# A change to a kernel

A Trainium2 kernel in raw Bass. Each change is traced through the code before it is run; then its result is given, and at the end why.

## The inputs

From the reference program:

~~~python
D_MODEL = 1024
BATCH = 1
SEQ = 512
DEPTH = 2
F32 = jnp.float32
N_MIXERS = 4
N_META = 16
EXPAND = 2
D_INNER = EXPAND * D_MODEL
RMS_EPS = 1e-6
LN_EPS = 1e-5
ROPE_THETA = 10000.0
Q_BLOCK = 128
HY_SHORT = 3
HY_EMB = 33
HY_BANDS = (HY_EMB - 1) // 2
HY_HIDDEN = 64
HY_SHORT_DECAY_PCT = 0.3
HY_LONG_DECAY_PCT = 1.5
HY_DECAY_TARGET = 1e-2
HY_FILTER_EPS = 1e-6
DA_HEAD_DIM = 64
DA_V_DIM = 2 * DA_HEAD_DIM
DA_HEADS = D_INNER // DA_V_DIM
DA_QK = DA_HEADS * 2 * DA_HEAD_DIM
DA_NORM_EPS = 1e-5
GDN_HEAD_DIM = 128
GDN_V_HEADS = D_INNER // GDN_HEAD_DIM
GDN_K_HEADS = GDN_V_HEADS // 2
GDN_QK = GDN_K_HEADS * GDN_HEAD_DIM
GDN_SHORT = 3
GDN_CHUNK = 64
CF_WIDTH = 31
N_A = (DEPTH + 3) // N_MIXERS
N_B = (DEPTH + 2) // N_MIXERS
N_C = (DEPTH + 1) // N_MIXERS
N_D = DEPTH // N_MIXERS
DEPTH_2 = 1
HEAD_DIM = 64
NEG_INF = -1e30
Q_BLOCK_2 = 64
A_HEADS = 8
IDX_HEADS = 8
IDX_DIM = 32
DSA_TOPK_MAX = 256
B_HEADS = 8
B_KV_HEADS = 2
B_GROUP = B_HEADS // B_KV_HEADS
CMP_LEN = 32
def setup_inputs(seed=0):
    out = dict(first_inputs(seed))
    for name, value in second_inputs(seed + 1).items():
        if name != "x":
            out[name + "_2"] = value
    return out
def setup_inputs(seed=0):
    import zlib
    import numpy as np
    out = dict(_drawn_inputs(seed))
    spreads = {}
    factors = {'hy_f_b1': 8.0,
     'hy_f_b2': 6.544,
     'hy_f_b3': 5.294,
     'hy_f_freq': 6.596,
     'da_subln': 3.635,
     'norm_mix_2': 4.785,
     'pe_k_2': 8.0,
     'w1_k_2': 2.672,
     'w2_k_2': 2.895,
     'pe_v_2': 3.696,
     'norm_ffn_2': 2.826,
     'b_group_2': 5.207,
     'b_expert_2': 6.355,
     'norm_final_2': 2.825}
    for name, (base, spread) in spreads.items():
        noise = np.random.default_rng([zlib.crc32(name.encode()), seed]).standard_normal(out[name].shape)
        drawn = base * np.exp(spread * noise) if base else spread * noise
        out[name] = jnp.asarray(drawn.astype(out[name].dtype))
    for name, factor in factors.items():
        out[name] = (out[name] * factor).astype(out[name].dtype)
    return out
~~~

## The kernel

This version passes the check below. Parts that the changes do not touch are left out, as marked.

~~~python
import math
import numpy as np
import concourse.bass as bass
from concourse import mybir
from contextlib import ExitStack
F32 = mybir.dt.float32
F32R = mybir.dt.float32r
I32 = mybir.dt.int32
U32 = mybir.dt.uint32
ALU = mybir.AluOpType
ACT = mybir.ActivationFunctionType
AX = mybir.AxisListType
# ... lines 13 to 17 left out
BASE = 16512
# ... lines 19 to 30 left out
    def mark(self, name, *event):
        return self.step(name, event, 1)
    def land(self, name, *event):
        return self.step(name, event, 16)
# ... lines 35 to 45 left out
    def wait_ge(self, name, *event):
        self.until(name, self.signals.reached(name, event))
# ... lines 48 to 54 left out
    def then_inc(self, handle, by):
        return self
# ... lines 57 to 66 left out
def hi_part(e, hi, src, scale=1.0):
    return e.activation(hi, src, ACT.Copy, bias=0.0, scale=scale)
def lo_part(e, lo, src, hi):
    return e.tensor_tensor(lo, src, hi.bitcast(F32), ALU.subtract)
# ... lines 71 to 85 left out
def build(nc, stack, I, C, out):
    S = Signals()
    mark, land = S.mark, S.land
    def sb(name, shape, dt, at):
        return nc.alloc_sbuf_tensor_at(name, shape, dt, offset=at, align_bytes=16)
# ... lines 91 to 163 left out
    RING = BASE
# ... lines 165 to 226 left out
    def scalar_weights(e, w, last):
        for i in each_chunk("scalar", last):
# ... lines 229 to 243 left out
            hi_part(e, split_of(i)[0], raw_of(i)).then_inc(*mark("w.hi", i))
    def lo_weights(e, w, engine, last):
        for i in each_chunk(engine, last):
            if lo_by(i)[0] == f"w.lo.{engine}":
# ... lines 248 to 253 left out
                lo_part(e, lo, raw_of(i), hi).then_inc(*mark(*lo_by(i)))
    at = RING + 8192 * 7
    HN = at
    hn_h, hn_l = (sb(n, [128, 8, T], F32R, HN + 16896 * i) for i, n in enumerate(("hn_h", "hn_l")))
    at += 2 * 16896
    HT = at
# ... lines 260 to 262 left out
    ones = sb("ones", [128, 128], F32, at + 512)
    identr = sb("identr", [128, 128], F32R, at + 1024)
    VECN = 400
    vec = sb("vec", [128, VECN], F32, at + 1536)
    at = (at + 1536 + 4 * VECN + 24 + 31) // 32 * 32
# ... lines 268 to 300 left out
    def gpsimd_inputs(e, w):
        e.memset(ident[:], 0.0).then_inc(*mark("in.pool", "zero"))
        e.memset(ones[:], 1.0).then_inc(*mark("in.pool", "ones"))
        w.wait_ge("in.pool", "zero")
# ... lines 305 to 327 left out
    def scalar_inputs(e, w):
        w.wait_ge("in.pool", "ident")
        hi_part(e, identr[:], ident[:]).then_inc(*mark("in.act", "identr"))
# ... lines 331 to 337 left out
            e.tensor_copy(vec[:, 128 * b:128 * b + n], bank[b][:, 0:n]).then_inc(*mark("in.vec", "vec", b))
# ... lines 339 to 358 left out
    def tensor_rstd(e, w, x, n, width, banks):
        half = n // 2 if n > 512 else n
        w.wait_ge("in.pool", "ones")
# ... lines 362 to 371 left out
    def scalar_norm(e, w, x, n, tmp):
        for k in range(8):
            w.wait_ge(f"{x}.vec", "scaled", k)
            hi_part(e, hn_h[:, k, 0:n], tmp[k % 2][:, 0:n]).then_inc(*mark(f"{x}.act", "hi", k))
    def vector_norm(e, w, x, src, g, n, tmp, r):
        for k in range(8):
# ... lines 378 to 382 left out
            if k % 2:
                w.wait_ge(f"{x}.act", "hi", k)
                lo_part(e, hn_l[:, k, 0:n], tmp[1][:, 0:n], hn_h[:, k, 0:n]).then_inc(*mark(f"{x}.vec", "lo", k))
    def gpsimd_norm(e, w, x, n, tmp):
        for k in range(0, 8, 2):
            w.wait_ge(f"{x}.act", "hi", k)
            lo_part(e, hn_l[:, k, 0:n], tmp[0][:, 0:n], hn_h[:, k, 0:n]).then_inc(*mark(f"{x}.pool", "lo", k))
# ... lines 390 to 438 left out
    tl_raw = sb("tl_raw", [128, 4, 256], F32, HT + 12768)
# ... lines 440 to 473 left out
        for kind, x, step in HY:
# ... lines 475 to 505 left out
    def scalar_hyena(e, w):
        last = first["hyo", 0] - 1
        for kind, x, step in HY:
            pr = pairs[step % 4]
            if kind == "net":
                w.wait_ge("hy.vec", "angle", x)
                act(e, hid0[:, 0:530], fa[:], ACT.Sin).then_inc(*mark("hy.act", "net", x))
                if x == 2:
                    first_norm_over(w)
                    w.wait_ge("hy.act", "net", 2)
                    for hi, src in hdn_pieces(slice(0, 64)):
                        hi_part(e, hi, src).then_inc(*mark("hy.act", "hdn"))
# ... lines 518 to 522 left out
            u, cc = ub[hy_nu[x] % 4], c1[hy_nu[x] % 3]
# ... lines 524 to 538 left out
            else:
# ... lines 540 to 542 left out
                act(e, halves(cc[:]), src, ACT.Identity, bias=V["b_in"][:, 48 + c:49 + c]).then_inc(*mark("hy.act", "evicted", x))
# ... lines 544 to 547 left out
            e.scalar_tensor_tensor(x, y, -c, x, ALU.mult, ALU.add).then_inc(*mark("vec"))
# ... lines 549 to 553 left out
    def vector_hyena(e, w):
        last = first["hyo", 0] - 1
        for kind, x, step in HY:
# ... lines 557 to 572 left out
            if x == (5, 1, 0):
                w.wait_ge("hy.act", "hdn")
                for (hi, src), (lo, _) in zip(hdn_pieces(slice(0, 64)), hdn_pieces(slice(64, 128))):
                    lo_part(e, lo, src, hi).then_inc(*mark("hy.vec", "hdn"))
            lo_weights(e, w, "vec", min(first["hy", j, s] + 1, last))
            u, cc = ub[hy_nu[x] % 4], c1[hy_nu[x] % 3]
            w.wait_ge("hy.act", "evicted", x)
            if s == 3:
                e.scalar_tensor_tensor(cc[:], th[h][:], 1.0, cc[:], ALU.add, ALU.mult).then_inc(*mark("hy.vec", "silu", x))
                w.wait_ge("hy.vec", "silu", x)
                e.scalar_tensor_tensor(gg[:, c, :], gg[:, c, :], 0.5, cc[:], ALU.mult, ALU.mult).then_inc(*mark("hy.vec", "done", x))
# ... lines 584 to 592 left out
    def gpsimd_hyena(e, w):
        last = first["hyo", 0] - 1
# ... lines 595 to 597 left out
        for kind, x, step in HY:
# ... lines 599 to 601 left out
            lo_weights(e, w, "pool", min(first["hy", j, s] + 1, last))
# ... lines 603 to 605 left out
    def sync_hyena(e, w):
        last = first["hyo", 0] - 1
        for j in range(8):
            if j == 0:
# ... lines 610 to 612 left out
                for d, src in [(zT, C["zT"])] + [(fw[i], I[f"hy_f_w{i + 1}"][0]) for i in range(3)]:
                    e.dma_start(d[:], src).then_inc(*land("f"))
                for i, name in enumerate(("b1", "b2", "b3", "freq")):
                    e.dma_start(fv[:, i:i + 1], I["hy_f_" + name].rearrange("a p -> p a")).then_inc(*land("f"))
            if j == 5:
# ... lines 618 to 624 stand in the diff
                sync_weights(e, w, min(first["hy", j, s] + 3, last))
    def first_norm_over(w):
        for k in range(8):
            normed(w, "n0", k)
# ... lines 629 to 632 left out
        w.wait_ge("w.done", first["hyo", 0] - 1)
    TILE, FREQ = (128, 128, 41), (128, 128, 57)
    mats_h = sb("mats_h", [128, 6, 2, 266], F32R, HN)
    mats_l = sb("mats_l", [128, 6, 2, 266], F32R, HN + 12768)
# ... lines 637 to 646 stand in the diff
    dec = sb("dec", [128, 3, 2, 256], F32, RING + 40960)
    flh = [sb(f"fl_h{i}", [128, 4, 256], F32R, RING + x) for i, x in enumerate((8192, 12288))]
    fll = [sb(f"fl_l{i}", [128, 4, 256], F32R, RING + x) for i, x in enumerate((32768, 36864))]
    flx = sb("fl_x", [128, 4, 256], F32R, RING + 49152)
    vTh = [sb(f"vT_h{i}", [128, 2, 256], F32R, RING + x) for i, x in enumerate((4096, 6144))]
    vTl = [sb(f"vT_l{i}", [128, 2, 256], F32R, RING + x) for i, x in enumerate((53248, 55296))]
    vTx = sb("vT_x", [128, 2, 256], F32R, HT + 14336)
    Y_h = sb("Y_h", [128, 5, 2, 256], F32R, HT)
    prods = sb("prods", [128, 2, 2, 256], F32, HT + 10240)
    tl_x = sb("tl_x", [128, 4, 256], F32R, PH2 + 4544)
    Y_l = sb("Y_l", [128, 4, 2, 256], F32R, PH2 + 8640)
    lf_raw = sb("lf_raw", [128, 2, 3, 3, 57], F32, PH2 + 8640)
    lb_raw = sb("lb_raw", [128, 4, 266], F32, PH2 + 12752)
# ... lines 660 to 664 left out
    fbank, vb = bank[0], [bank[1], bank[2], bank[3]]
# ... lines 666 to 668 left out
    def taken(x, i):
        return x[:, 128 * i:128 * i + TILE[i]]
    def again(x):
        return x[..., 265:311].rearrange("p (a b) -> p a b", a=2)[:, :, 0:9]
    def twice(x):
# ... lines 674 to 683 stand in the diff
        par, f = divmod(z, 2)
        return [(whole(2 * par + slot, f), par ^ slot)]
    def of_fl(z, slot):
        if z == 4:
            return [(rest(slot, EVEN), FL[slot]), (rest(slot, ODD), FL[3 - slot])]
        par, f = divmod(z, 2)
        return [(whole(2 * par + slot, f), FL[2 * par + slot])]
# ... lines 691 to 694 left out
    def sync_w4(e, w, c):
        if c:
            w.wait_ge("cv.vec", "w4", c - 1)
        for r in range(2):
            e.dma_start(w4r[64 * r:64 * r + 64], I["hy_f_w4"][0].rearrange("k (d c) -> k d c", d=2)[:, :, 256 * c:256 * c + 256]).then_inc(*land("w4", c))
    def sync_conv(e, w):
        hyena_over(w)
# ... lines 702 to 708 stand in the diff
            e.dma_start(dec[:], C["dec"][c]).then_inc(*land("dec", c))
            if c < 7:
                sync_w4(e, w, c + 1)
        n = first["hyo", 0]
        filters_over(w)
        sync_weights(e, w, n)
        w.wait_ge("cv.pe", "freq", 7, 4)
# ... lines 716 to 722 stand in the diff
        w.wait_ge("w4", c)
        if c:
            w.wait_ge("cv.act", "w4", c - 1)
            w.wait_ge("cv.pool", "w4", c - 1)
            hp_free(w, c, 0)
        e.tensor_tensor(w4s[:, 0, :], w4r[:, 0, :], w4r[:, 1, :], ALU.add).then_inc(*mark("cv.vec", "w4s", c))
        e.tensor_tensor(w4s[:, 1, :], w4r[:, 0, :], w4r[:, 1, :], ALU.subtract).then_inc(*mark("cv.vec", "w4", c))
    def scalar_w4(e, w, c):
        w.wait_ge("cv.vec", "w4", c)
        if c:
            w.wait_ge("cv.pe", "taps", c - 1, 5)
# ... lines 734 to 740 stand in the diff
        w.wait_ge("cv.pool", "w4", c)
        w.wait_ge("hy.vec", "hdn")
        if step:
            w.wait_ge("cv.vec", "hp", c, step - 1)
        elif c:
            w.wait_ge("cv.vec", "norm", c - 1)
        for s in range(2):
# ... lines 748 to 754 stand in the diff
            w.wait_ge("cv.vec", "fl", c - 1, i)
    def hp_free(w, c, i):
# ... lines 757 to 763 stand in the diff
        ab = dec[0:n, i].rearrange("p s c -> p (s c)")
        w.wait_ge("cv.pe", "taps", c, step)
        w.wait_ge("dec", c)
        hp_free(w, c, i)
        e.tensor_tensor(hp[0:n, m, :], fbank[0:n, :], ab, ALU.mult).then_inc(*mark("cv.vec", "hp", c, step))
        if m == 0:
            return
        if i == 0:
            w.wait_ge("cv.vec", "hp", c, step)
            w.wait_ge("cv.act", "abs0", c, i)
            w.wait_ge("cv.act", "abs", c, i)
            x, y = hp[0:1, 0, 0:256], hp[0:1, 1, 0:256]
# ... lines 776 to 778 left out
            w.wait_ge("cv.vec", "zero1", c)
            e.tensor_copy(y, x).then_inc(*mark("cv.vec", "zero", c))
            w.wait_ge("cv.vec", "zero", c)
        else:
# ... lines 783 to 788 stand in the diff
    def scalar_filter(e, w, c, step):
        i, m = step // 2, step % 2
        n = TILE[i]
        w.wait_ge("cv.vec", "hp", c, step)
        if m:
            act(e, dec[0:n, i].rearrange("p s c -> p (s c)"), hp[0:n, 1, :], ACT.Abs).then_inc(*mark("cv.act", "abs", c, i))
# ... lines 795 to 797 left out
        elif c >= 2:
            w.wait_ge("cv.vec", "y0", c - 2, 1)
        elif c:
            w.wait_ge("cv.vec", "ab", c - 1, 2)
# ... lines 802 to 821 stand in the diff
        r = rn[:, 2 * c:2 * c + 2]
        w.wait_ge("cv.pe", "norm", c)
        ts(e, r, fbank[:, 0:2], 1e-6, None, ALU.add).then_inc(*mark("cv.vec", "norm", c))
        w.wait_ge("cv.vec", "norm", c)
        e.reciprocal(r, r).then_inc(*mark("cv.vec", "rnorm", c))
    def gpsimd_fold(e, w, c, h):
        v = vv[:, 2 * c + h, :]
        if h:
            w.wait_ge("cv.pe", "turned", c, 0)
        elif c:
            w.wait_ge("cv.pe", "turned", c - 1, 1)
        for m, f in enumerate(fold):
            e.tensor_tensor(f[:, 1:264], v[:, 1:264], v[:, 527:264:-1], ALU.subtract if m else ALU.add).then_inc(*mark("cv.pool", "folds", c, h, m))
            e.tensor_copy(f[:, 0:265:264], v[:, 0:265:264]).then_inc(*mark("cv.pool", "folds", c, h, m))
            w.wait_ge("cv.pool", "folds", c, h, m)
            e.tensor_copy(again(f[:]), twice(f[:])).then_inc(*mark("cv.pool", "fold", c, h, m))
    def tensor_turned(e, w, c, h):
        if h == 0 and c:
            for i in range(3):
                w.wait_ge("cv.vec", "vT", c - 1, i)
        w.wait_ge("cv.pool", "pads")
        for m in range(2):
            w.wait_ge("cv.pool", "fold", c, h, m)
            for i, n in enumerate(TILE):
                t = e.transpose(vb[i][0:n, 256 * m + 128 * h:256 * m + 128 * h + 128], taken(fold[m], i), ident[:])
        t.then_inc(*mark("cv.pe", "turned", c, h))
    def scalar_turned(e, w, c):
        w.wait_ge("cv.pe", "turned", c, 1)
# ... lines 850 to 862 stand in the diff
            w.wait_ge("cv.pe", "freq", c - 1, 4)
        for i in range(3):
            hi, lo = (vTh[i], vTl[i]) if i < 2 else (vTx[0:9], vTx[0:9])
            w.wait_ge("cv.act", "vT", c, i)
            src = vb[i][:, :] if i < 2 else vb[i][0:9, :]
            lo_part(e, lo[:], src.rearrange("p (m c) -> p m c", m=2), hi[:]).then_inc(*mark("cv.vec", "vT", c, i))
    def vector_sums(e, w, c, i):
        hi, lo, src = (flh[i], fll[i], fsum[:, i]) if i < 2 else (flx[0:9], flx[0:9], fsum[0:9, i])
        w.wait_ge("cv.act", "fl", c, i)
        lo_part(e, lo[:], src, hi[:]).then_inc(*mark("cv.vec", "fl", c, i))
    def tensor_freq(e, w, c, z, part):
        b = trans[(c + z) % 2][part]
        if z >= 2:
            if part:
                w.wait_ge("cv.act", "hc", c, z - 2)
            else:
                w.wait_ge("cv.vec", "prod", c, z - 2)
        elif c:
            if part:
                w.wait_ge("cv.act", "d", c - 1, z)
            else:
                w.wait_ge("cv.vec", "y0", c - 1, z)
        if z == 4:
            w.wait_ge("cv.vec", "lf")
        else:
            w.wait_ge("cv.vec", "tl")
        name = "fl" if part else "vT"
        h, l, x = (flh, fll, flx) if part else (vTh, vTl, vTx)
        for slot in range(2):
            if z < 4:
                w.wait_ge("cv.vec", "mats", 2 * (z // 2) + slot)
            out = b[0:FREQ[z // 2], 256 * slot:256 * slot + 256]
            terms = of_fl(z, slot) if part else of_vT(z, slot)
            for t, ((tiles, left_), kind) in enumerate(terms):
                for i in range(2):
# ... lines 898 to 904 stand in the diff
        c_, z_ = freq_before(c, z, 2)
        w.wait_ge("cv.pe", "freq", c, z)
        w.wait_ge("wf")
        if c_ >= 0:
            w.wait_ge("cv.vec", "prod", c_, z_)
        else:
            w.wait_ge("cv.vec", "lb")
        act(e, hcs[(c + z) % 2][0:n].rearrange("p a b -> p (a b)"), trans[(c + z) % 2][1][0:n, :], ACT.Copy, scale=wf[0:n, z:z + 1]).then_inc(*mark("cv.act", "hc", c, z))
    def scalar_product(e, w, c, z):
        n = FREQ[z // 2]
# ... lines 915 to 920 stand in the diff
        H, X = hcs[(c + z) % 2][0:n], trans[(c + z) % 2][0][0:n, :].rearrange("p (a b) -> p a b", a=2)
        r = rr[(c + z) % 2][0:n]
        w.wait_ge("cv.act", "hc", c, z)
        c_, z_ = freq_before(c, z, 1)
        if c_ >= 0:
            w.wait_ge("cv.vec", "im", c_, z_)
        else:
            w.wait_ge("cv.vec", "mats", 5)
            w.wait_ge("cv.vec", "tl")
        e.tensor_tensor(prods[0:n], X.unsqueeze(2).broadcast_to([n, 2, 2, 256]), H.unsqueeze(1).broadcast_to([n, 2, 2, 256]),
                        ALU.mult).then_inc(*mark("cv.vec", "prod", c, z))
        w.wait_ge("cv.vec", "prod", c, z)
        c_, z_ = freq_before(c, z, 2)
        if c_ >= 0:
            w.wait_ge("cv.pool", "Y", c_, z_)
        e.tensor_tensor(r[:, 0, :], prods[0:n, 0, 0, :], prods[0:n, 1, 1, :], ALU.subtract).then_inc(*mark("cv.vec", "re", c, z))
        e.tensor_tensor(r[:, 1, :], prods[0:n, 0, 1, :], prods[0:n, 1, 0, :], ALU.add).then_inc(*mark("cv.vec", "im", c, z))
    def gpsimd_freq(e, w, c, z):
        w.wait_ge("cv.act", "Y", c, z)
        if z < 4:
            if c == 0:
                w.wait_ge("cv.vec", "lf")
                w.wait_ge("cv.vec", "lb")
            lo_part(e, Y_l[:, z], rr[(c + z) % 2][:], Y_h[:, z]).then_inc(*mark("cv.pool", "Y", c, z))
        else:
            lo_part(e, Y_h[0:17, 4], rr[(c + z) % 2][0:17], Y_h[0:17, 4]).then_inc(*mark("cv.pool", "Y", c, z))
    def tensor_back(e, w, c, h):
        bs, bd = trans[(c + 1 + h) % 2]
        cc = slice(128 * h, 128 * h + 128)
        w.wait_ge("cv.vec", "prod", c, 3 + h)
        w.wait_ge("cv.act", "hc", c, 3 + h)
        w.wait_ge("cv.vec", "mats", 5)
        for z in range(4):
            par, f = divmod(z, 2)
            w.wait_ge("cv.pool", "Y", c, z)
            for b, slot, m in ((bs, par, (0, 5)[par]), (bd, 1 - par, (1, 4)[par])):
                mm3(e, b[:, 0:266], (Y_h[:, z, slot, cc], Y_l[:, z, slot, cc]), (mats_h[:, m, f, :], mats_l[:, m, f, :]), z == 0, False)
    def tensor_back_end(e, w, c, h):
        bs, bd = trans[(c + 1 + h) % 2]
        cc = slice(128 * h, 128 * h + 128)
# ... lines 961 to 967 stand in the diff
        w.wait_ge("cv.pe", "back", c, h)
        w.wait_ge("cv.vec", "rnorm", c)
        if h:
            w.wait_ge("cv.vec", "y0", c, 0)
# ... lines 972 to 976 left out
    def scalar_out(e, w, c, h):
        w.wait_ge("cv.vec" if c == 7 else "cv.pool", "y", c, h)
        hi_part(e, yh[:, 2 * c + h, :], y_of(c, h)).then_inc(*mark("cv.act", "y", c, h))
    def vector_back(e, w, c, h):
# ... lines 981 to 989 left out
        e.scalar_tensor_tensor(y_s[:, 265:528], bs[:, 263:0:-1], r, y_d[:, 263:0:-1], ALU.mult, ALU.subtract).then_inc(*mark("cv.vec", "y0", c, h))
# ... lines 991 to 998 left out
    def gpsimd_back(e, w, c, h):
# ... lines 1000 to 1003 left out
            e.tensor_tensor(y_s, y_s, gg[:, ch, :], ALU.mult).then_inc(*mark("cv.pool", "y", c, h))
        w.wait_ge("cv.act", "y", c, h)
        lo_part(e, yl[:, ch, :], y_s, yh[:, ch, :]).then_inc(*mark("cv.pool", "yl", c, h))
    def tensor_conv(e, w):
# ... lines 1008 to 1019 stand in the diff
                if c < 7 and z in (1, 3):
                    tensor_turned(e, w, c + 1, z // 2)
                if c < 7 and z == 3:
# ... lines 1023 to 1029 left out
    def scalar_conv(e, w):
        hyena_over(w)
        scalar_w4(e, w, 0)
        def matrix(m):
            w.wait_ge("m")
# ... lines 1035 to 1053 stand in the diff
                    scalar_filter(e, w, c + 1, z if z < 4 else 5)
                scalar_freq(e, w, c, z)
                if c < 7 and z == 3:
                    scalar_filter(e, w, c + 1, 4)
# ... lines 1058 to 1071 left out
    def vector_conv(e, w):
        hyena_over(w)
        def matrix(m):
            w.wait_ge("cv.act", "mats", m)
# ... lines 1076 to 1094 stand in the diff
            x = lf[k][32:41, :, 4]
# ... lines 1096 to 1102 stand in the diff
                    vector_filter(e, w, c + 1, z if z < 4 else 5)
                    if z == 3:
                        vector_filter(e, w, c + 1, 4)
                vector_freq(e, w, c, z)
# ... lines 1107 to 1109 left out
            if c < 7:
                vector_turned(e, w, c + 1)
# ... lines 1112 to 1115 left out
            if c < 7:
                vector_sums(e, w, c + 1, 2)
                vector_filter_end(e, w, c + 1)
            if c < 6:
                vector_w4(e, w, c + 2)
            vector_back(e, w, c, 1)
# ... lines 1122 to 1142 stand in the diff
                gpsimd_w4(e, w, c + 2)
            gpsimd_back(e, w, c, 1)
    def conv_over(w):
        w.wait_ge("cv.pe", "back", 7, 1)
# ... lines 1147 to 1149 left out
    oT = sb("oT", [128, 8, T], F32, HN)
    r1 = sb("r1", [128, T], F32, HN + 16896)
# ... lines 1152 to 1162 left out
    def tensor_sums(e, w, x, blocks):
        for j in blocks:
            a = BLOCKS[j][0]
            t = e.matmul(bank[6][:, 304 + j:305 + j], lhsT=x[:, a:a + 128], rhs=ones[:, 0:1], start=True, stop=True)
# ... lines 1167 to 1178 left out
    def sync_hyo(e, w):
# ... lines 1180 to 1186 left out
        e.dma_start(cs_t[:], C["rope"][0]).then_inc(*land("rope"))
        e.dma_start(sn_t[:], C["rope"][1]).then_inc(*land("rope"))
        sync_weights(e, w, first["da", 1, 0] + 1)
    def tensor_hyo(e, w):
        w.wait_ge("cv.vec", "norm", 7)
        for i in range(3):
            w.wait_ge("cv.vec", "vT", 7, i)
        w.wait_ge("in.pool", "ones")
        for m in range(8):
# ... lines 1196 to 1200 left out
            for i in range(2):
# ... lines 1202 to 1204 left out
                for k in range(16):
                    if (m, i, k) == (7, 1, 4):
                        w.wait_ge("hyo.vec", "acc", 7, 0)
                        tensor_sums(e, w, sqa, BLOCKS_OF[0]).then_inc(*mark("hyo.pe", "sum", 0))
# ... lines 1209 to 1226 left out
    def scalar_root(e, w, z):
        c = columns_of(z)
        w.wait_ge("hyo.pe", "sum", z)
# ... lines 1230 to 1257 left out
    def vector_hyo(e, w):
        conv_over(w)
        for m in range(8):
# ... lines 1261 to 1267 left out
            if m == 3:
                w.wait_ge("hyo.act", "lam")
                e.tensor_tensor(stat[:, 2:3], stat[:, 1:2], stat[:, 0:1], ALU.subtract).then_inc(*mark("hyo.vec", "lam"))
# ... lines 1271 to 1280 left out
    def vector_low(e, w, z, k):
        c = slice(*HALF[z])
        w.wait_ge("n1.act", "hi", z, k)
        e.scalar_tensor_tensor(hn_l[:, k, c], hT[:, k, c], V["pre1"][:, k:k + 1], hn_h[:, k, c].bitcast(F32), ALU.mult,
                               ALU.subtract).then_inc(*mark("n1.vec", "lo", z, k))
# ... lines 1286 to 1298 left out
    def scalar_step(e, w, z, k):
        c = slice(*HALF[z])
        w.wait_ge("n1.vec", "h", z, k)
        hi_part(e, hn_h[:, k, c], hT[:, k, c], V["pre1"][:, k:k + 1]).then_inc(*mark("n1.act", "hi", z, k))
# ... lines 1303 to 1305 left out
    at = A + 32768
# ... lines 1307 to 1427 left out
    def tensor_first_head(e, w):
        w.wait_ge("hyo.vec", "evicted", 7, 0)
        for z in range(2):
            for k in range(8):
                if (z, k) == (0, 3):
                    w.wait_ge("hyo.vec", "acc", 7, 1)
                    tensor_sums(e, w, sqa, BLOCKS_OF[1]).then_inc(*mark("hyo.pe", "sum", 1))
# ... lines 1435 to 1441 left out
    def tensor_first_norm(e, w, i):
        if i == 0:
            w.wait_ge("n1.vec", "acc")
            w.wait_ge("hyo.act", "r")
            tensor_sums(e, w, sq8[:, 0], range(5)).then_inc(*mark("n1.pe", "sum"))
# ... lines 1447 to 1576 left out
    def scalar_first_head(e, w):
# ... lines 1578 to 1594 left out
        w.wait_ge("n1.pe", "sum")
# ... lines 1596 to 1601 left out
    def scalar_da(e, w):
        scalar_first_head(e, w)
        for kind, h, *of in DA:
# ... lines 1605 to 1631 left out
            elif kind == "rotated":
# ... lines 1633 to 1638 left out
                hi_part(e, qk_h[b][:, d], QR[s][:, 0:width]).then_inc(*mark("da.act", "qk", h, s))
            elif kind == "turn_v":
# ... lines 1641 to 1643 left out
                hi_part(e, vt_h[b][:, 0:4, :], values).then_inc(*mark("da.act", "v", h))
            elif kind == "v16":
# ... lines 1646 to 1649 left out
                hi_part(e, vt_h[b][0:16, 4, :], mbank[0:16, 384:512], rt2[0:16, 0:1]).then_inc(*mark("da.act", "v16", h))
# ... lines 1651 to 1665 left out
            elif kind == "turn_p":
# ... lines 1667 to 1671 left out
                hi_part(e, pT_h[:, :, c], tbank.rearrange("p (j q) -> p j q", j=4)).then_inc(*mark("da.act", "pT", h, i))
                if i == 3:
                    w.wait_ge("da.pe", "p16", h, 3)
                    hi_part(e, pM_h[:], mbank[0:16, :]).then_inc(*mark("da.act", "pM", h))
# ... lines 1676 to 1685 left out
            elif kind == "og_hi":
                w.wait_ge("da.vec", "normal", h)
                w.wait_ge("w.done", DAO - 1)
                hi_part(e, ogh[:, h, :], og[:, h, :]).then_inc(*mark("dao.act", "hi", h))
# ... lines 1690 to 1693 left out
    def vector_da(e, w):
# ... lines 1695 to 1711 left out
        for kind, h, *of in DA:
# ... lines 1713 to 1736 left out
            elif kind == "rotated":
# ... lines 1738 to 1749 left out
                lo_part(e, qk_l[b][:, d], QR[s][:, 0:width], qk_h[b][:, d]).then_inc(*mark("da.vec", "qk", h, s))
# ... lines 1751 to 1754 left out
            elif kind == "low_v":
                w.wait_ge("da.act", "v", h)
                lo_part(e, vt_l[b][:, 0:4, :], values, vt_h[b][:, 0:4, :]).then_inc(*mark("da.vec", "v", h))
# ... lines 1758 to 1760 left out
            elif kind == "v16":
                w.wait_ge("da.act", "v16", h)
                e.scalar_tensor_tensor(vt_l[b][0:16, 4, :], mbank[0:16, 384:512], rt2[0:16, 0:1], vt_h[b][0:16, 4, :].bitcast(F32), ALU.mult,
                                       ALU.subtract).then_inc(*mark("da.vec", "v16", h))
# ... lines 1765 to 1788 left out
            elif kind == "turn_p":
# ... lines 1790 to 1792 left out
                lo_part(e, pT_l[:, :, c], tbank.rearrange("p (j q) -> p j q", j=4), pT_h[:, :, c]).then_inc(*mark("da.vec", "pT", h, i))
                if i == 3:
                    w.wait_ge("da.act", "pM", h)
                    lo_part(e, pM_l[:], mbank[0:16, :], pM_h[:]).then_inc(*mark("da.vec", "pM", h))
# ... lines 1797 to 1813 left out
            elif kind == "og_lo":
# ... lines 1815 to 1823 left out
                lo_part(e, ogl[:, h, :], og[:, h, :], ogh[:, h, :]).then_inc(*mark("dao.vec", "lo", h))
# ... lines 1825 to 1849 left out
    def sync_dao(e, w):
# ... lines 1851 to 1853 left out
        e.dma_start(cmask[:], C["cmask"]).then_inc(*land("pos"))
        e.dma_start(frq[:], C["fr"]).then_inc(*land("pos"))
# ... lines 1856 to 1878 left out
                e.tensor_copy(pf[:], pi[:]).then_inc(*mark("vec"))
# ... lines 1880 to 1913 left out
    at = A + 24576
# ... lines 1915 to 1924 left out
    at = A + 29184
# ... lines 1926 to 1933 left out
    at = B
# ... lines 1935 to 1949 left out
    at = B
# ... lines 1951 to 1980 left out
    def left(w, x):
# ... lines 1982 to 2012 left out
        elif x in (9, 10):
            act(e, craw[x - 9][:, 0:L], b, ACT.Copy).then_inc(*mark("px.act", "left", x))
        elif x in values_at:
# ... lines 2016 to 2507 left out
    at = B + 32768
# ... lines 2509 to 2511 left out
    at = A + 38400
# ... lines 2513 to 2589 left out
    def scalar_hidden(e, w, z):
# ... lines 2591 to 2595 left out
        for g in range(2):
            hi_part(e, hd_h[:, z, g], heads4(hid[:, z, g, :])).then_inc(*mark("cp.act", "hd", z, g))
    def vector_hidden(e, w, z):
# ... lines 2599 to 2602 left out
        for g in range(2):
            w.wait_ge("cp.act", "hd", z, g)
            lo_part(e, hd_l[:, z, g], heads4(hid[:, z, g, :]), hd_h[:, z, g]).then_inc(*mark("cp.vec", "hd", z, g))
# ... lines 2606 to 2618 left out
    def scalar_kv(e, w):
        w.wait_ge("cp.pe", "kc")
        hi_part(e, kc_h[:], bank[4][:, 0:64].rearrange("p (g n) -> p g n", g=2)).then_inc(*mark("cp.act", "kc"))
        w.wait_ge("cp.pe", "vc")
        hi_part(e, vc_h[:], bank[5][:, 0:128].rearrange("p (g d) -> p g d", g=2)).then_inc(*mark("cp.act", "vc"))
    def vector_kv(e, w):
        w.wait_ge("cp.act", "kc")
        lo_part(e, kc_l[:], bank[4][:, 0:64].rearrange("p (g n) -> p g n", g=2), kc_h[:]).then_inc(*mark("cp.vec", "kc"))
        w.wait_ge("cp.act", "vc")
        lo_part(e, vc_l[:], bank[5][:, 0:128].rearrange("p (g d) -> p g d", g=2), vc_h[:]).then_inc(*mark("cp.vec", "vc"))
# ... lines 2629 to 2654 left out
    def scalar_compressed(e, w, i, step):
# ... lines 2656 to 2658 left out
        else:
            w.wait_ge("ns.pe", "cT", i)
            hi_part(e, cT(i)[0], cT_source(i)).then_inc(*mark("ns.act", "cT", i))
    def vector_compressed(e, w, i, step):
        mx, l = sm[:, 48:56], sm[:, 56:64]
        if step == 0:
# ... lines 2665 to 2670 left out
            for g in range(2):
                hs = slice(4 * g, 4 * g + 4)
                e.tensor_tensor(cx[:, hs, :], s3[:, g], wide(mx[:, hs], 32), ALU.subtract).then_inc(*mark("ns.vec", "sub", i))
            w.wait_ge("ns.act", "exp", i)
            e.tensor_reduce(l, cx[:], AX.X, ALU.add).then_inc(*mark("ns.vec", "sum", i))
            w.wait_ge("ns.vec", "sum", i)
            e.reciprocal(l, l).then_inc(*mark("ns.vec", "rsum", i))
            e.tensor_tensor(cx[:], cx[:], cmask[:, i, :].unsqueeze(1).broadcast_to([128, 8, 32]), ALU.mult).then_inc(*mark("ns.vec", "masked", i))
# ... lines 2679 to 2683 left out
        else:
            w.wait_ge("ns.act", "cT", i)
            lo_part(e, cT(i)[1], cT_source(i), cT(i)[0]).then_inc(*mark("ns.vec", "cT", i))
# ... lines 2687 to 2823 left out
    def scalar_out2(e, w):
        nsa_over(w)
        for z in "ab":
            hi, lo, src = branch[z]
            hi_part(e, hi[:], src[:]).then_inc(*mark("o2.act", "o", z))
        for i in range(16):
            z, m = "ab"[i // 8], i % 8
            scalar_weights(e, w, first["br", z, m // 4] + 1)
            if z == "b":
                w.wait_ge("o2.vec", "sum", m)
                hi_part(e, m_h[:, m, :], br["b"][:, m, :], 0.5).then_inc(*mark("o2.act", "merged", m))
        for g in range(4):
            scalar_weights(e, w, first["wo", g] + 1)
    def vector_out2(e, w):
        nsa_over(w)
        for z in "ab":
            hi, lo, src = branch[z]
            w.wait_ge("o2.act", "o", z)
            lo_part(e, lo[:], src[:], hi[:]).then_inc(*mark("o2.vec", "o", z))
        w.own("o2.vec")
        for i in range(16):
# ... lines 2845 to 2853 left out
            if z == "b":
                y = br["b"][:, m, :]
                w.wait_ge("o2.vec", "gated", i)
                e.tensor_tensor(y, y, br["a"][:, m, :], ALU.add).then_inc(*mark("o2.vec", "sum", m))
                w.wait_ge("o2.vec", "sum", m)
                w.wait_ge("o2.act", "merged", m)
                e.scalar_tensor_tensor(m_l[:, m, :], y, 0.5, m_h[:, m, :].bitcast(F32), ALU.mult, ALU.subtract).then_inc(*mark("o2.vec", "merged", m))
# ... lines 2861 to 2876 left out
    at = A
# ... lines 2878 to 2889 left out
    before = sb("before", [128, 32, 32], F32, at + 8192)
# ... lines 2891 to 2924 left out
    def sync_router(e, w):
# ... lines 2926 to 2932 left out
        e.dma_start(iot[:], C["iot"]).then_inc(*land("ro"))
        e.dma_start(code[:], C["code"]).then_inc(*land("ro"))
        e.dma_start(before[:].rearrange("p a b -> p (a b)"), C["before"].partition_broadcast(128)).then_inc(*land("ro"))
# ... lines 2936 to 2987 left out
    def vector_first(e, w, x, n, names, top, d, eq, idx, hot, event):
# ... lines 2989 to 2991 left out
        e.tensor_tensor(d, x, wide(top, n), ALU.subtract).then_inc(*mark("ro.vec"))
# ... lines 2993 to 3000 left out
    def vector_router(e, w):
# ... lines 3002 to 3030 left out
        e.tensor_tensor(rs[:, 7], rs[:, 6], rs[:, 3], ALU.subtract).then_inc(*mark("ro.vec", "gap"))
# ... lines 3032 to 3077 left out
        e.tensor_tensor(bl, bl, ex, ALU.subtract).then_inc(*mark("ro.vec"))
# ... lines 3079 to 3139 left out
    def scalar_turn_x(e, w, n):
        for g in range(2):
# ... lines 3142 to 3145 left out
            hi_part(e, hi, src).then_inc(*mark("mo.act", "xT", n, g))
    def vector_turn_x(e, w, n):
        for g in range(2):
            hi, lo, src = x_parts(n, g)
            w.wait_ge("mo.act", "xT", n, g)
            lo_part(e, lo, src, hi).then_inc(*mark("mo.vec", "xT", n, g))
# ... lines 3152 to 3186 left out
    def scalar_turn_a(e, w, n):
# ... lines 3188 to 3190 left out
        hi_part(e, aT[n % 2][0][:], a_source(n)).then_inc(*mark("mo.act", "aT", n))
    def vector_turn_a(e, w, n):
        w.wait_ge("mo.act", "aT", n)
        lo_part(e, aT[n % 2][1][:], a_source(n), aT[n % 2][0][:]).then_inc(*mark("mo.vec", "aT", n))
# ... lines 3195 to 3289 left out
    def scalar_final(e, w):
        for j in range(4):
            w.wait_ge("fin.vec", "sum", j)
# ... lines 3293 to 3295 left out
    def vector_final(e, w):
        for j in range(4):
# ... lines 3298 to 3301 left out
            e.tensor_tensor(acc[:, j, :], acc[:, j, :], f[:, 0, :], ALU.add).then_inc(*mark("fin.vec", "sum", j))
# ... lines 3303 to 3387 left out
        upcoming.update(sync=0, gather=0, scalar=0, vec=0, pool=0, choose=0)
    begin()
    for engine in (sync, scalar, vector, gpsimd, tensor):
        engine(Dry(), Waits(Dry(), S))
    for name in S.counts:
        S.handles[name] = stack.enter_context(nc.semaphore("s_" + name.replace(".", "_")))
# ... lines 3394 to 3400 left out
def constants():
    c = {}
    t = np.linspace(0.0, 1.0, T, dtype=np.float32)[:, None]
    w = np.float32(2.0 * math.pi) * np.arange(T, dtype=np.float32)[:, None] / np.float32(T)
    bands = np.linspace(1e-4, 15.0, 16, dtype=np.float32)[None, :]
    z = np.concatenate([t, np.cos(bands * w), -np.sin(bands * w)], axis=-1).astype(np.float32)
    zz = np.zeros((33, 530), np.float32)
# ... lines 3408 to 3411 left out
    deltas = np.abs(np.linspace(lo, hi, E, dtype=np.float32))
    decay = np.exp(-t * deltas[None, :]).astype(np.float32)
    both = np.zeros((2, 265, E), np.float32)
    both[0] = decay[0:265]
# ... lines 3416 to 3422 stand in the diff
    odd = np.pi * np.mod(np.outer(j, 2 * j + 1), 1056) / 528
    ce, se, co, so = np.cos(even), np.sin(even), np.cos(odd), np.sin(odd)
# ... lines 3425 to 3431 stand in the diff
        dec[:, :, i] = both[:, o].reshape(2, 128, 8, 256).transpose(2, 1, 0, 3)
        for m, x in enumerate((ce, se, co, so, co.T, so.T)):
            mats[:, m, i, 0:265] = x[o]
        for k, (x, y) in enumerate(((ce, so), (se, co))):
            for a in (0, 17, 32):
                lf[:, k, 0:2, i, a:a + 9] = x[o, None, 256:265]
            for a in (9, 41, 49):
                lf[:, k, 0:3:2, i, a:a + 8] = y[o, None, 256:264]
    for q in (0, 9, 32):
        dec[:, q:q + 9, 2] = both[:, 256:265].reshape(2, 9, 8, 256).transpose(2, 1, 0, 3)
        for m, x in enumerate((ce, se, co, so)):
            tl[q:q + 9, m] = x[256:265, 0:256]
        for k, (x, y) in enumerate(((ce, so), (se, co))):
            for a in (0, 17, 32):
                lf[q:q + 9, k, 0:2, 2, a:a + 9] = x[256:265, None, 256:265]
            for a in (9, 41, 49):
                lf[q:q + 9, k, 0:3:2, 2, a:a + 8] = y[256:265, None, 256:264]
    for a in (0, 17, 32):
        lb[a:a + 9, 0, 0:265], lb[a:a + 9, 2, 0:265] = ce[256:265], se[256:265]
        wf[a + 8, 4] = 1 / 1056
    for a in (9, 41, 49):
        lb[a:a + 8, 1, 0:265], lb[a:a + 8, 3, 0:265] = so.T[256:264], -co.T[256:264]
    c["dec"], c["mats"], c["wf"] = dec, mats.reshape(128, 6, 532), wf
# ... lines 3455 to 3462 left out
    c["fr"] = np.stack([np.tile(inv64, 4), np.tile(np.concatenate([-one32, one32]), 2), np.tile(inv32, 8),
                        np.tile(np.concatenate([-one16, one16]), 4)], axis=1).astype(np.float32)
# ... lines 3465 to 3480 left out
def kernel(**inputs):
# ... lines 3482 to 3484 left out
    arrays, I, C = {}, {}, {}
    for name in _USED:
        a = np.ascontiguousarray(inputs[name])
        arrays["in_" + name] = a
        I[name] = nc.dram_tensor("in_" + name, a.shape, mybir.dt.from_np(a.dtype), kind="ExternalInput").ap()
    for name, a in constants().items():
        a = np.ascontiguousarray(a)
        arrays["c_" + name] = a
        C[name] = nc.dram_tensor("c_" + name, a.shape, mybir.dt.from_np(a.dtype), kind="ExternalInput").ap()
# ... lines 3494 to 3497 left out
~~~

## The check

Each version is built for the chip and then run in the instruction-level simulator with its race detector on. The run must end, and the outputs must be finite and agree with the reference within bounds. A version can fail by a data race, a semaphore race, a deadlock, NaN or inf, wrong values, a read of memory that it has not written, or a refusal by the build. The simulator fills memory that was never written with NaN and refuses most reads of bytes that still belong to an earlier tile.

## Change 1, to the kernel above

~~~diff
--- before.py
+++ after.py
@@ -618,7 +618,7 @@
                 w.wait_ge("hy.act", "net", 2)
                 for m in (0, 3):
                     e.dma_start(mraw[:, m:m + 3].rearrange("p a b c -> p a (b c)"), C["mats"][:, m:m + 3]).then_inc(*land("m"))
-                e.dma_start(tl_raw[0:41], C["tl"]).then_inc(*land("m"))
+                e.dma_start(tl_raw[:], C["tl"]).then_inc(*land("m"))
                 first_norm_over(w)
                 sync_w4(e, w, 0)
             for s in (1, 2, 0, 3):
@@ -637,10 +637,10 @@
     lf = [sb(f"lf{i}", [128, 3, 5, 57], F32R, x) for i, x in enumerate((HN + 25536, PH2 + 25024))]
     lb_x = sb("lb_x", [128, 4, 266], F32R, HN + 28960)
     rn = sb("rn", [128, 16], F32, HN + 33216)
-    wf = sb("wf", [128, 5], F32, HN + 33280)
+    wf = sb("wf", [128, 6], F32, HN + 33280)
     fold = [sb("fold0", [128, 311], F32, PH2 + 28448), sb("fold1", [128, 311], F32, RING + 47104)]
     w4h = sb("w4h", [128, 2, 256], F32R, RING)
-    w4l = sb("w4l", [64, 2, 256], F32R, RING + 2048)
+    w4l = sb("w4l", [128, 2, 256], F32R, RING + 2048)
     fsum = sb("fsum", [128, 3, 4, 256], F32, RING + 16384)
     hp = sb("hp", [128, 2, 512], F32, RING + 28672)
     w4s = sb("w4s", [128, 2, 256], F32, RING + 28672)
@@ -674,10 +674,10 @@
         return x[..., 256:265].unsqueeze(1).broadcast_to([x.shape[0], 2, 9])
     def whole(m, f):
         c = slice(128 * f, 128 * f + 128)
-        return [(mats_h[:, m, i, c], mats_l[:, m, i, c]) for i in range(2)], tl_x[0:41, m, c]
+        return [(mats_h[:, m, i, c], mats_l[:, m, i, c]) for i in range(2)], tl_x[:, m, c]
     def rest(k, which):
         x = lf[k][:, which]
-        return [(x[:, i, :], x[:, 2 + i, :]) for i in range(2)], x[0:41, 4, :]
+        return [(x[:, i, :], x[:, 2 + i, :]) for i in range(2)], x[:, 4, :]
     def of_vT(z, slot):
         if z == 4:
             return [(rest(slot, BOTH), slot)]
@@ -702,7 +702,7 @@
         e.dma_start(dec[:], C["dec"][0]).then_inc(*land("dec", 0))
         e.dma_start(wf[:], C["wf"]).then_inc(*land("wf"))
         e.dma_start(lf_raw[:].rearrange("p a b c d -> p (a b c d)"), C["lf"]).then_inc(*land("left"))
-        e.dma_start(lb_raw[0:57], C["lb"]).then_inc(*land("left"))
+        e.dma_start(lb_raw[:], C["lb"]).then_inc(*land("left"))
         sync_w4(e, w, 1)
         for c in range(1, 8):
             w.wait_ge("cv.pe", "norm", c - 1)
@@ -716,7 +716,6 @@
         sync_weights(e, w, n + 2)
     def filters_over(w):
         w.wait_ge("cv.pe", "norm", 7)
-        w.wait_ge("cv.pool", "sum", 7, 2)
         w.wait_ge("cv.act", "fl", 7, 2)
         w.wait_ge("cv.vec", "fl", 7, 2)
     def vector_w4(e, w, c):
@@ -734,7 +733,7 @@
         hi_part(e, w4h[:], w4s[:]).then_inc(*mark("cv.act", "w4", c))
     def gpsimd_w4(e, w, c):
         w.wait_ge("cv.act", "w4", c)
-        lo_part(e, w4l[:], w4s[0:64], w4h[0:64]).then_inc(*mark("cv.pool", "w4", c))
+        lo_part(e, w4l[0:64], w4s[0:64], w4h[0:64]).then_inc(*mark("cv.pool", "w4", c))
     def tensor_filter(e, w, c, step):
         i, m = step // 2, step % 2
         w.wait_ge("cv.act", "w4", c)
@@ -748,7 +747,7 @@
             out = fbank[0:TILE[i], 256 * s:256 * s + 256]
             a = taken(hdnS[:, s, :], i)
             e.matmul(out, lhsT=a, rhs=w4h[:, m, :], start=True, stop=False)
-            t = e.matmul(out, lhsT=a[0:64], rhs=w4l[:, m, :], start=False, stop=True)
+            t = e.matmul(out, lhsT=a, rhs=w4l[:, m, :], start=False, stop=True)
         t.then_inc(*mark("cv.pe", "taps", c, step))
     def sums_free(w, c, i):
         if c:
@@ -757,7 +756,6 @@
         if c or i:
             c_, i_ = (c, i - 1) if i else (c - 1, 2)
             w.wait_ge("cv.vec", "sum", c_, i_)
-            w.wait_ge("cv.pool", "sum", c_, i_)
     def vector_filter(e, w, c, step):
         i, m = step // 2, step % 2
         n = TILE[i]
@@ -783,6 +781,7 @@
             w.wait_ge("cv.vec", "hp", c, step)
         sums_free(w, c, i)
         e.tensor_tensor(fsum[0:n, i, 0:2, :], hp[0:n, :, 0:256], hp[0:n, :, 256:512], ALU.add).then_inc(*mark("cv.vec", "sum", c, i))
+        e.tensor_tensor(fsum[0:n, i, 2:4, :], hp[0:n, :, 0:256], hp[0:n, :, 256:512], ALU.subtract).then_inc(*mark("cv.vec", "sum", c, i))
         w.wait_ge("cv.act", "abs0", c, i)
         w.wait_ge("cv.act", "abs", c, i)
         e.tensor_tensor(ab, ab, abs0[0:n], ALU.max).then_inc(*mark("cv.vec", "ab", c, i))
@@ -802,20 +801,15 @@
         else:
             w.wait_ge("hy.vec", "hdn")
         act(e, abs0[0:n], hp[0:n, 0, :], ACT.Abs).then_inc(*mark("cv.act", "abs0", c, i))
-    def gpsimd_filter(e, w, c, step):
-        i, m = step // 2, step % 2
-        n = TILE[i]
-        if m:
-            w.wait_ge("cv.vec", "zero" if i == 0 else "hp", *((c,) if i == 0 else (c, step)))
-            sums_free(w, c, i)
-            e.tensor_tensor(fsum[0:n, i, 2:4, :], hp[0:n, :, 0:256], hp[0:n, :, 256:512], ALU.subtract).then_inc(*mark("cv.pool", "sum", c, i))
     def tensor_filter_end(e, w, c):
         w.wait_ge("cv.vec", "hp", c, 5)
+        w.wait_ge("wf")
+        once = wf[:, 5:6]
         for h in range(2):
-            for i, n in enumerate((128, 128, 9)):
+            for i in range(3):
                 w.wait_ge("cv.vec", "ab", c, i)
                 for s in range(2):
-                    t = e.matmul(fbank[:, h:h + 1], lhsT=dec[0:n, i, s, 128 * h:128 * h + 128], rhs=ones[0:n, 0:1],
+                    t = e.matmul(fbank[:, h:h + 1], lhsT=dec[:, i, s, 128 * h:128 * h + 128], rhs=once if i == 2 else ones[:, 0:1],
                                  start=(i == 0 and s == 0), stop=(i == 2 and s == 1))
         t.then_inc(*mark("cv.pe", "norm", c))
     def vector_filter_end(e, w, c):
@@ -850,13 +844,14 @@
         if c:
             w.wait_ge("cv.pe", "freq", c - 1, 4)
         else:
-            w.wait_ge("cv.vec", "tl")
+            w.wait_ge("cv.pool", "zero", "vT")
         for i, n in enumerate(TILE):
             hi_part(e, (vTh[i] if i < 2 else vTx)[0:n], vb[i][0:n, :].rearrange("p (m c) -> p m c", m=2)).then_inc(*mark("cv.act", "vT", c, i))
     def scalar_sums(e, w, c):
         for i, n in enumerate(TILE):
             w.wait_ge("cv.vec", "sum", c, i)
-            w.wait_ge("cv.pool", "sum", c, i)
+            if i == 2:
+                w.wait_ge("cv.pool", "zero", "fl")
             hi_part(e, (flh[i] if i < 2 else flx)[0:n], fsum[0:n, i]).then_inc(*mark("cv.act", "fl", c, i))
     def vector_turned(e, w, c):
         if c:
@@ -898,7 +893,7 @@
                     w.wait_ge("cv.vec", name, c, i)
                     mm3(e, out, tiles[i], (h[i][:, kind, :], l[i][:, kind, :]), t == 0 and i == 0, False)
                 w.wait_ge("cv.vec", name, c, 2)
-                last = e.matmul(out, lhsT=left_, rhs=x[0:41, kind, :], start=False, stop=t == len(terms) - 1)
+                last = e.matmul(out, lhsT=left_, rhs=x[:, kind, :], start=False, stop=t == len(terms) - 1)
         last.then_inc(*mark("cv.pe", "freq" if part else "signal", c, z))
     def scalar_freq(e, w, c, z):
         n = FREQ[z // 2]
@@ -915,6 +910,8 @@
         w.wait_ge("cv.vec", "im", c, z)
         if c:
             w.wait_ge("cv.pe", "back", c - 1, 1)
+        elif z == 4:
+            w.wait_ge("cv.pool", "zero", "Y")
         hi_part(e, Y_h[0:n, z], rr[(c + z) % 2][0:n]).then_inc(*mark("cv.act", "Y", c, z))
     def vector_freq(e, w, c, z):
         n = FREQ[z // 2]
@@ -961,7 +958,7 @@
         w.wait_ge("cv.pool", "Y", c, 4)
         w.wait_ge("cv.vec", "lb")
         for b, slot, k, stop in ((bs, 0, 0, False), (bs, 1, 1, True), (bd, 1, 2, False), (bd, 0, 3, True)):
-            t = e.matmul(b[:, 0:266], lhsT=Y_h[0:57, 4, slot, cc], rhs=lb_x[0:57, k, :], start=False, stop=stop)
+            t = e.matmul(b[:, 0:266], lhsT=Y_h[:, 4, slot, cc], rhs=lb_x[:, k, :], start=False, stop=stop)
         t.then_inc(*mark("cv.pe", "back", c, h))
     def scalar_back(e, w, c, h):
         bd = trans[(c + 1 + h) % 2][1]
@@ -1008,12 +1005,15 @@
         hyena_over(w)
         for step in range(6):
             tensor_filter(e, w, 0, step)
-            if step in (1, 3):
-                tensor_turned(e, w, 0, step // 2)
+            if step in (1, 2):
+                tensor_turned(e, w, 0, step - 1)
+            elif step == 3:
+                tensor_freq(e, w, 0, 0, 0)
         tensor_filter_end(e, w, 0)
         for c in range(8):
             for z in range(5):
-                tensor_freq(e, w, c, z, 0)
+                if c or z:
+                    tensor_freq(e, w, c, z, 0)
                 if c < 7:
                     tensor_filter(e, w, c + 1, z if z < 4 else 5)
                 tensor_freq(e, w, c, z, 1)
@@ -1035,19 +1035,20 @@
             hi_part(e, mats_h[:, m], mraw[:, m]).then_inc(*mark("cv.act", "mats", m))
         matrix(0)
         matrix(1)
-        hi_part(e, tl_x[0:41], tl_raw[0:41]).then_inc(*mark("cv.act", "tl"))
+        hi_part(e, tl_x[:], tl_raw[:]).then_inc(*mark("cv.act", "tl"))
         for step in range(6):
             scalar_filter(e, w, 0, step)
-            if step < 4:
-                matrix(step + 2)
-        scalar_turned(e, w, 0)
+            if step == 2:
+                scalar_turned(e, w, 0)
         scalar_sums(e, w, 0)
+        scalar_w4(e, w, 1)
+        for m in range(2, 6):
+            matrix(m)
         w.wait_ge("left")
         for k in range(2):
             hi_part(e, lf[k][:, :, 0:2], lf_raw[:, k, :, 0:2]).then_inc(*mark("cv.act", "lf"))
-            hi_part(e, lf[k][0:41, :, 4], lf_raw[0:41, k, :, 2]).then_inc(*mark("cv.act", "lf"))
-        hi_part(e, lb_x[0:57], lb_raw[0:57]).then_inc(*mark("cv.act", "lb"))
-        scalar_w4(e, w, 1)
+            hi_part(e, lf[k][:, :, 4], lf_raw[:, k, :, 2]).then_inc(*mark("cv.act", "lf"))
+        hi_part(e, lb_x[:], lb_raw[:]).then_inc(*mark("cv.act", "lb"))
         for c in range(8):
             for z in range(5):
                 if c < 7:
@@ -1076,19 +1077,20 @@
             lo_part(e, mats_l[:, m], mraw[:, m], mats_h[:, m]).then_inc(*mark("cv.vec", "mats", m))
         vector_w4(e, w, 0)
         for step in range(6):
-            if step == 2:
+            if step < 2:
+                matrix(step)
+            elif step == 2:
                 w.wait_ge("cv.act", "tl")
                 lo_part(e, tl_x[32:41], tl_raw[32:41], tl_x[32:41]).then_inc(*mark("cv.vec", "tl"))
-            elif step < 2:
-                matrix(step)
-            else:
-                matrix(step - 1)
             vector_filter(e, w, 0, step)
-        vector_filter_end(e, w, 0)
-        vector_turned(e, w, 0)
+            if step == 2:
+                vector_turned(e, w, 0)
         for i in range(3):
             vector_sums(e, w, 0, i)
-        matrix(5)
+        vector_w4(e, w, 1)
+        vector_filter_end(e, w, 0)
+        for m in range(2, 6):
+            matrix(m)
         w.wait_ge("cv.act", "lf")
         for k in range(2):
             lo_part(e, lf[k][:, :, 2:4], lf_raw[:, k, :, 0:2], lf[k][:, :, 0:2]).then_inc(*mark("cv.vec", "lf"))
@@ -1096,7 +1098,6 @@
             lo_part(e, x, lf_raw[32:41, k, :, 2], x).then_inc(*mark("cv.vec", "lf"))
         w.wait_ge("cv.act", "lb")
         lo_part(e, lb_x[32:49], lb_raw[32:49], lb_x[32:49]).then_inc(*mark("cv.vec", "lb"))
-        vector_w4(e, w, 1)
         for c in range(8):
             for z in range(5):
                 if c < 7:
@@ -1122,21 +1123,26 @@
             vector_skip(e, w, c, 1)
     def gpsimd_conv(e, w):
         hyena_over(w)
-        gpsimd_w4(e, w, 0)
         for f in fold:
             e.memset(f[:, 274:288], 0.0).then_inc(*mark("cv.pool", "pads"))
+        w.wait_ge("cv.pool", "pads")
+        nil = fold[0][:, 274:275]
+        e.tensor_copy(w4l[:].rearrange("p a b -> p (a b)"), nil.broadcast_to([128, 512])).then_inc(*mark("cv.pool", "zero", "w4"))
+        w.wait_ge("cv.pool", "zero", "w4")
+        gpsimd_w4(e, w, 0)
         gpsimd_fold(e, w, 0, 0)
-        for step in range(6):
-            gpsimd_filter(e, w, 0, step)
-            if step == 1:
-                gpsimd_fold(e, w, 0, 1)
+        w.wait_ge("cv.vec", "tl")
+        e.tensor_copy(vTx[:].rearrange("p a b -> p (a b)"), nil.broadcast_to([128, 512])).then_inc(*mark("cv.pool", "zero", "vT"))
+        gpsimd_fold(e, w, 0, 1)
+        e.tensor_copy(flx[:].rearrange("p a b -> p (a b)"), nil.broadcast_to([128, 1024])).then_inc(*mark("cv.pool", "zero", "fl"))
         gpsimd_w4(e, w, 1)
+        w.wait_ge("cv.vec", "mats", 5)
+        e.tensor_copy(Y_h[:, 4].rearrange("p a b -> p (a b)"), nil.broadcast_to([128, 512])).then_inc(*mark("cv.pool", "zero", "Y"))
         for c in range(8):
             for z in range(5):
                 if c < 7:
                     if z in (0, 2):
                         gpsimd_fold(e, w, c + 1, z // 2)
-                    gpsimd_filter(e, w, c + 1, z if z < 4 else 5)
                 gpsimd_freq(e, w, c, z)
             gpsimd_back(e, w, c, 0)
             if c < 6:
@@ -3416,7 +3422,7 @@
     both[1, 1:264] = decay[527:264:-1]
     dec = np.zeros((8, 128, 3, 2, 256), np.float32)
     mats = np.zeros((128, 6, 2, 266), np.float32)
-    tl, lb = np.zeros((41, 4, 256), np.float32), np.zeros((57, 4, 266), np.float32)
+    tl, lb = np.zeros((128, 4, 256), np.float32), np.zeros((128, 4, 266), np.float32)
     lf = np.zeros((128, 2, 3, 3, 57), np.float32)
     j = np.arange(265)
     even = 2 * np.pi * np.mod(np.outer(j, j), 528) / 528
@@ -3425,7 +3431,8 @@
     se[:, 0] = se[0] = se[:, 264] = se[264] = 0
     co[:, 264] = so[:, 264] = 0
     co[264] = 0
-    wf = np.full((128, 5), 2 / 1056, np.float32)
+    wf = np.full((128, 6), 2 / 1056, np.float32)
+    wf[:, 5] = np.arange(128) < 9
     wf[0, 0] = 1 / 1056
     for i in range(2):
         o = slice(128 * i, 128 * i + 128)
~~~

### Trace

1. The hunks, in order.
- `tl_raw` DMA: 41 to 128 rows. `wf`: [128,6]. `w4l`: 128 partitions at RING+2048.
- `whole` and `rest` return 128 rows of `tl_x` and `lf[..][:,4]`. `lb_raw` DMA: 128 rows.
- `filters_over`, `hp_free`: drop waits on `cv.pool sum`. `gpsimd_w4` writes `w4l[0:64]`; `tensor_filter` uses K=128.
- `vector_filter` takes over the subtract into `fsum[...,2:4,:]`; `gpsimd_filter` is removed. `tensor_filter_end` uses K=128 and `once`.
- `scalar_turned`, `scalar_sums`, `scalar_product`: waits on new `cv.pool zero` events. `tensor_freq`, `tensor_back_end`: K=128.
- Prologues of PE, ACT, DVE and Pool are reordered; Pool gains four zero-fills.
- Constants: `tl`, `lb` become 128 rows; `wf[:,5]` is 1 on rows 0 to 8.

2. Tile extents. `wf` grows from 20 to 24 bytes, HN+33280 to 33304. `rn` ends at 33216+64 = 33280, and tiles are 16-aligned, so a following tile could start no earlier than 33312. `w4l` still covers 2048 to 4096 of RING, below `vTh[0]` at 4096. The other tiles keep their allocation.

3. The zero source. `nil = fold[0][:, 274:275]` is read after `w.wait_ge("cv.pool", "pads")`. Does a fold overwrite column 274? The fold writes 0:265, and `again` splits 265:311 into two runs of 23 and takes 9 of each: 265 to 273 and 288 to 296. Columns 274 to 287 stay 0.0. The F32 to F32R `tensor_copy` is SBUF to SBUF, legal on Pool.

4. `w4l` rows 64 to 127. Zeroed under `"zero","w4"`, waited for before `gpsimd_w4(0)`; PE waits for `cv.pool w4 0`, which is later on that semaphore. Later trips write rows 0:64 only. The stationary `a` already had 128 rows in the preceding matmul against `w4h`, so 0 times a finite value is added. For c = 1, Pool's overwrite waits for `cv.act w4 1`, behind `cv.pe taps 0,5`: write after read is ordered.

5. `tl_x` and `vTx`. ACT writes all rows of `tl_x` from a fully loaded `tl_raw`, rows 41 and up being zero constants. `vTx` at HT+14336 to 16384 overlaps `tl_raw` (HT+12768 to 16864). Is its zero-fill early? Pool waits for `cv.vec tl`, and DVE's `tl` itself waits for `cv.act tl`, so both readers are finished. ACT then writes rows 0:41 after `"zero","vT"`. `prods` ends at HT+14336, so nothing printed later dirties rows 41 and up.

6. `flx` occupies RING+49152 to 53248, clear of `fold1` (ends 48348) and `vTl` (from 53248). Its fill follows `hyena_over`. ACT's i = 2 conversion waits for `"zero","fl"`, DVE waits for `fl` on ACT, PE for `fl` on DVE. The chain is complete.

7. `Y_h[:,4]` is HT+8192 to 10240. The constant block is 6·2·266·4 = 12768 bytes below `tl_raw`, which suggests `mraw` lies at HT; its allocation is left out. The fill waits for `cv.vec mats 5`, the last reader of `mraw`. ACT at c = 0, z = 4 waits for `"zero","Y"` and writes rows 0:57. Slots z < 4 are behind `im`, which follows DVE's own wait for mats 5.

8. `lf` and `lb`. ACT now writes all 128 rows of `lf[k][:,:,4]` and of `lb_x`; constants are zero outside the named rows. `lb_raw`, PH2+12752 to 17008, overlaps `Y_l` (8640 to 16832), but `gpsimd_freq` waits for `lf` and `lb` at c = 0, and `scalar_freq` waits for `lb` before `hcs`.

9. Norm sum. `dec[:, 2]` rows 41 and up come from the full DMA as zeros; rows 9 to 40 hold finite maxima and meet `once` = 0. Rows 0 to 8 give the old sum. PE's wait for `ab` covers the `dec` load, because DVE waited for `dec` at `hp`.

10. Subtract on DVE. Does it see row 0 after the zeroing? The i = 0 branch waits for `zero`, the else branch for `hp`; the add and the subtract both follow. Two increments share `("sum",c,i)`. ACT and `hp_free` wait for that event after both have been marked, if `reached` returns the last count, as the shared `("fold", ...)`-style marks such as `folds` and `hdn` require; the body is left out. `fsum` reuse waits for `fl c-1,i` on DVE, itself behind ACT. The removed Pool waits guarded only the removed Pool reader.

11. Prologue by hand, looking for a cycle.
- PE: taps 0, 1, turned(0,0), taps 2, turned(0,1), taps 3, signal(0,0), taps 4, 5, norm.
- DVE: w4 0, mats 0, hp 0, mats 1, hp 1, tl, hp 2, vT, hp 3 to 5, sums, w4 1, norm, mats 2 to 5.
- ACT: w4 0, mats 0, 1, tl, filters 0 to 2, vT, filters 3 to 5, fl, w4 1, mats 2 to 5, lf, lb.
- Pool: w4 0, fold 0, zero vT, fold 1, zero fl, w4 1, zero Y.

Turned(0,1) needs fold 1, which needs turned(0,0) and `tl`; DVE's `tl` itself waits only for ACT's `tl`, behind hp 0 and hp 1 in DVE's order. DVE's vT needs ACT's vT, which needs turned(0,1) after taps 2; taps 2 needs hp 1. No circle. Signal(0,0) needs `tl`, mats 0 and 1, and vT, all ahead of hp 3.

12. Could `vector_w4(1)` overwrite `hp` too soon? `w4s` aliases `hp`. `hp_free(1,0)` waits for `sum 0,2`, and DVE has already waited for ACT's `abs0` and `abs` at i = 2. Loop step hp(1,0) follows taps that waited for `cv.pool w4 1`. `vector_filter_end(0)` reads `fbank` before tensor_filter(1,0), which waits for `cv.vec norm 0`.

13. Signal(0,0) issued early: its bank `trans[0][0]` must survive taps 4, 5 and the norm matmuls in `fbank`. The old loop already put tensor_filter(1,0) between signal and freq, so the two banks are used disjointly. DVE reads the signal after `hc`, hence after PE's later freq increment. MATMULs start and complete in program order per the Trainium skill's TensorE page, so signal is finished. The loop guard `if c or z` issues it once only.

14. Last trip. `filters_over` waits for norm 7 and `fl 7,2`; taps reading `w4l` precede norm 7, and `hp` readers precede them. The ring reuse of `flx` has unchanged bytes per partition; the wait for `freq 7,4` remains.

15. Weighing. No fault was found. The riskiest access is the `vTx` zero-fill over `tl_raw`, closed by `w.wait_ge("cv.vec", "tl")`; next is `Y_h[:,4]`, closed by the wait for mats 5. Residual doubt lies in left-out tile placements and the signal helper. The forecast is a pass.

Verdict before the run: it passes the check (chance of passing: 87 in 100).

### Result

The version passed the check. It also gave the right result on a Trainium2 chip.

## Why change 1 passed

A near version failed with a data race:

~~~text
RaceCondition: Serialization hazard (Pool instruction with Q7 core 0 reading SBUF partitions 64-79 then Pool instruction with Q7 core 4 reading SBUF partitions 64-79): the earlier instruction is Pool instruction #52 and engine Pool is only synchronized with Pool instructions through #51 when the current instruction issues; two Q7 cores both reading, or both writing, the same 16 SBUF partitions at the same time can corrupt data and hang the Pool engine (seen on trn2 hardware). Make the Pool engine wait for the earlier instruction's completion before it issues the current one.
Earlier instruction:
[cut]
~~~

From that version to this one:

~~~diff
--- before.py
+++ after.py
@@ -1128,5 +1128,6 @@
         w.wait_ge("cv.pool", "pads")
         nil = fold[0][:, 274:275]
-        e.tensor_copy(w4l[64:128].rearrange("p a b -> p (a b)"), nil[64:128].broadcast_to([64, 512])).then_inc(*mark("cv.pool", "zero", "w4"))
+        e.tensor_copy(w4l[:].rearrange("p a b -> p (a b)"), nil.broadcast_to([128, 512])).then_inc(*mark("cv.pool", "zero", "w4"))
+        w.wait_ge("cv.pool", "zero", "w4")
         gpsimd_w4(e, w, 0)
         gpsimd_fold(e, w, 0, 0)
~~~

The weakest place is Pool's first zero-fill. The near version filled only the needed rows, with `nil[64:128].broadcast_to([64, 512])`. In a Pool compute instruction the Q7 cores count from the operand's start partition, so core 0 read partitions 64-79. `gpsimd_w4` reads only `w4s[0:64]` and `w4h[0:64]`, on cores 0 to 3, so the later instruction is likely the first add of `gpsimd_fold(e, w, 0, 0)`, where core 4 reads partitions 64-79 of `v`. Nothing between them waited for the fill. The message says this directly: Pool is synchronized only through #51 and the earlier instruction is #52. The part shown does not name the second instruction.

The rule comes from the message: two Q7 cores both reading, or both writing, the same 16 partitions need a completion wait. The GPSIMD page also says that consecutive Pool instructions are no barrier between cores.

This version fills all of `w4l[:]` from `nil.broadcast_to([128, 512])`, so core k stays on 16k to 16k+15, as in the folds, and then has `w.wait_ge("cv.pool", "zero", "w4")`. By the message's rule either edit should close the pair; neither alone was run. The other three new fills also start at partition 0.

The trace in hindsight. The forecast was right, but the trace never tested the Q7 cores: step 4 quotes the wait as ordering the fill before `gpsimd_w4(0)` and does not see that the start partition decides. Steps 5, 6 and 7 order the other three fills soundly.

One false step: 10, "guarded only the removed Pool reader". The removed wait in `scalar_sums` guarded Pool's write of `fsum[..., 2:4]`; DVE's second `sum` mark now covers it.

Step 10 rested on the left-out body of `reached`, step 7 on the left-out placement of `mraw`, and step 13 inferred the banks of `trans`. The pass raised no objection to any of them in the simulator, and the chip gave the right result.

To carry over. When a change adds a Pool compute instruction on a partition sub-range, count its Q7 cores from the operand's start partition and compare them with the neighbouring Pool instructions; where two cores meet the same 16 partitions, look for a wait on the earlier one's completion.
